# A change to a kernel

A Trainium2 kernel in raw Bass. Each change is traced through the code before it is run; then its result is given, and at the end why.

## The inputs

From the reference program:

~~~python
D_MODEL = 1024
BATCH = 1
SEQ = 512
DEPTH = 2
HEAD_DIM = 64
D_MIX = D_MODEL
M_HEADS = 4
M_CHUNK = 64
G_HEADS = 4
G_CHUNK = 64
CONV_K = 4
N_HEADS = 8
N_KV_HEADS = 2
N_GROUP = N_HEADS // N_KV_HEADS
CMP_BLOCK = 32
CMP_STRIDE = 16
CMP_HIDDEN = 256
SLC_BLOCK = 64
N_SELECTED = 16
WINDOW = 512
Q_BLOCK = 128
ROPE_THETA = 10000.0
D_FF = 2816
EPS = 1e-6
NEG = -1e30
BIG = 1e30
M_WIDTH = M_HEADS * HEAD_DIM
G_WIDTH = G_HEADS * HEAD_DIM
N_WIDTH = N_HEADS * HEAD_DIM
KV_WIDTH = N_KV_HEADS * HEAD_DIM
M_IN = 4 * M_WIDTH + 2 * M_HEADS
G_IN = 4 * G_WIDTH + 2 * G_HEADS
N_IN = N_WIDTH + 6 * KV_WIDTH + 3 * N_HEADS
IN_WIDTH = M_IN + G_IN + N_IN
kernel_name = 'hybrid_mlstm_gdn_nsa_macaron'
_drawn_inputs = setup_inputs
def setup_inputs(seed: int = 0) -> dict:
    key = jax.random.key(seed)
    ks = jax.random.split(key, 20)
    f32 = jnp.float32
    nrm = lambda k, shape, s: jax.random.normal(k, shape, f32) * s
    x = nrm(ks[0], (BATCH, SEQ, D_MODEL), 1.0)
    c = nrm(ks[1], (BATCH, D_MODEL), 1.0)
    ada_w = nrm(ks[2], (DEPTH, D_MODEL, 9 * D_MODEL), 0.5 * D_MODEL ** -0.5)
    ada_b = nrm(ks[3], (DEPTH, 9 * D_MODEL), 0.01)
    norm_w = 1.0 + nrm(ks[4], (DEPTH, 3, D_MODEL), 0.02)
    ffn_w_up = nrm(ks[5], (DEPTH, 2, D_MODEL, 2 * D_FF), D_MODEL ** -0.5)
    ffn_w_down = nrm(ks[6], (DEPTH, 2, D_FF, D_MODEL), D_FF ** -0.5)
    w_in = nrm(ks[7], (DEPTH, D_MODEL, IN_WIDTH), D_MODEL ** -0.5)
    w_out = nrm(ks[8], (DEPTH, D_MIX, D_MODEL), D_MIX ** -0.5)
    i_b = nrm(ks[9], (DEPTH, 1, M_HEADS), 0.01)
    f_b = 3.0 + nrm(ks[10], (DEPTH, 1, M_HEADS), 0.1)
    mlstm_gate_b = jnp.concatenate([i_b, f_b], axis=1)
    mlstm_norm_w = 1.0 + nrm(ks[11], (DEPTH, HEAD_DIM), 0.02)
    gdn_conv_w = nrm(ks[12], (DEPTH, CONV_K, 3 * G_WIDTH), CONV_K ** -0.5)
    gdn_a_log = jnp.log(jax.random.uniform(ks[13], (DEPTH, G_HEADS), f32, 1.0, 16.0))
    dt = jnp.exp(jax.random.uniform(ks[14], (DEPTH, G_HEADS), f32, math.log(1e-3), math.log(1e-1)))
    gdn_dt_bias = dt + jnp.log(-jnp.expm1(-dt))
    gdn_norm_w = 1.0 + nrm(ks[15], (DEPTH, HEAD_DIM), 0.02)
    nsa_qk_norm = 1.0 + nrm(ks[16], (DEPTH, 4, HEAD_DIM), 0.02)
    nsa_cmp_pos = nrm(ks[17], (DEPTH, 2, CMP_BLOCK, HEAD_DIM), 0.02)
    nsa_cmp_w1 = nrm(ks[18], (DEPTH, 2, CMP_BLOCK * HEAD_DIM, CMP_HIDDEN), (CMP_BLOCK * HEAD_DIM) ** -0.5)
    nsa_cmp_w2 = nrm(ks[19], (DEPTH, 2, CMP_HIDDEN, HEAD_DIM), CMP_HIDDEN ** -0.5)
    return {'x': x, 'c': c, 'ada_w': ada_w, 'ada_b': ada_b, 'norm_w': norm_w,
            'ffn_w_up': ffn_w_up, 'ffn_w_down': ffn_w_down, 'w_in': w_in, 'w_out': w_out,
            'mlstm_gate_b': mlstm_gate_b, 'mlstm_norm_w': mlstm_norm_w,
            'gdn_conv_w': gdn_conv_w, 'gdn_a_log': gdn_a_log, 'gdn_dt_bias': gdn_dt_bias,
            'gdn_norm_w': gdn_norm_w, 'nsa_qk_norm': nsa_qk_norm, 'nsa_cmp_pos': nsa_cmp_pos,
            'nsa_cmp_w1': nsa_cmp_w1, 'nsa_cmp_w2': nsa_cmp_w2}
def setup_inputs(seed=0):
    import zlib
    import numpy as np
    out = dict(_drawn_inputs(seed))
    spreads = {}
    factors = {'ada_b': 4.539,
     'norm_w': 5.795,
     'mlstm_norm_w': 58.288,
     'gdn_a_log': 2.956,
     'gdn_norm_w': 8.0,
     'nsa_qk_norm': 8.0,
     'nsa_cmp_pos': 8.0}
    for name, (base, spread) in spreads.items():
        noise = np.random.default_rng([zlib.crc32(name.encode()), seed]).standard_normal(out[name].shape)
        drawn = base * np.exp(spread * noise) if base else spread * noise
        out[name] = jnp.asarray(drawn.astype(out[name].dtype))
    for name, factor in factors.items():
        out[name] = (out[name] * factor).astype(out[name].dtype)
    return out
~~~

## The kernel

This version passes the check below. Parts that the changes do not touch are left out, as marked.

~~~python
from contextlib import ExitStack
import numpy as np
import concourse.bass as bass
# ... lines 4 to 9 stand in the diff
D_MODEL, SEQ, DEPTH = 1024, 512, 2
D_FF = 2816
HD = 64
KT = D_MODEL // P
TT = SEQ // P
FT = D_FF // P
EPS = 1e-6
NEG = -1e30
M_HEADS, G_HEADS, N_HEADS, N_KV = 4, 4, 8, 2
GROUP = N_HEADS // N_KV
# ... lines 20 to 32 left out
C_KWN = C_VS + KV_W
C_VWN = C_KWN + KV_W
C_NG = C_VWN + KV_W
TOK_W = C_NG + 3 * N_HEADS
N_PG = 8
PG = TOK_W // N_PG
N_CONV = 3 * G_HEADS * HD // P
# ... lines 40 to 51 stand in the diff
    CONST_W += _w
def constants():
    p, f = np.arange(P)[:, None], np.arange(P)[None, :]
    c = {}
    c["ident"] = (p == f)
    c["ones"] = np.ones((P, P))
    c["upper"] = (p <= f)
    c["decay_sel"] = np.concatenate([(p > f), -1.0 * (p <= f)], 1)
    c["ident2"] = np.concatenate([(p == f), (p == f)], 1)
    c["causal"] = np.concatenate([np.zeros((P, SEQ - P)), np.where(f <= p, 0.0, NEG)], 1)
# ... lines 62 to 66 left out
    half = HD // 2
# ... lines 68 to 86 left out
def at(t, i):
    dims = " ".join("xyz"[:len(t.shape) - 2])
    return t[:, bass.ds(i, 1)].rearrange(f"p a {dims} -> p (a {dims.split()[0]}) {' '.join(dims.split()[1:])}")
def dram(t, *idx):
    n = len(idx)
    v = t[tuple(bass.ds(i, 1) for i in idx)]
    lead = " ".join("abc"[:n])
    return v.rearrange(f"{lead} p n -> ({lead} p) n")
class Stage:
    def __init__(self, nc):
        self.nc, self.ctx, self.nums = nc, ExitStack(), []
    def __enter__(self):
        self.ctx.__enter__()
        return self
    def sem(self, name):
        s = self.ctx.enter_context(self.nc.semaphore(name, num=FIRST_SEM + len(self.nums)))
        self.nums.append(s.num)
# ... lines 104 to 111 stand in the diff
        return self.ctx.__exit__(*a)
def load_stage(nc, e, x_t, c_t, const):
    with Stage(nc) as st:
        loaded, = st.sems("loaded")
        with nc.Block() as block:
# ... lines 117 to 187 stand in the diff
        (self.squared, self.summed, self.rooted, self.scaled, self.ready) = st.sems(
            " ".join(f"{n}{tag}" for n in "squared sumsq_ready root_ready scaled h_ready".split()))
        self.rstd = st.sb("rstd" + tag, [P, SEQ])
        self.root = st.sb("root" + tag, [P, SEQ])
    def scalar(self, act):
        nc, e = self.nc, self.e
        for k in range(KT):
            nc.scalar.activation(e.h[:, k], e.x[:, k], ACT.Square).then_inc(self.squared, 1)
        act.wait_ge(self.summed, 1)
        nc.scalar.activation(self.root[:], e.bank[7][:], ACT.Sqrt, bias=e.eps[:, 0:1], scale=1.0 / D_MODEL).then_inc(self.rooted, 1)
        for k in range(KT):
            act.wait_ge(self.scaled, k + 1)
            nc.scalar.activation(e.h[:, k], e.h[:, k], ACT.Identity, scale=e.coef[:, self.sub, k:k + 1],
                                 bias=e.mod[:, 3 * self.sub * KT + k:3 * self.sub * KT + k + 1]).then_inc(self.ready, 1)
    def tensor(self, pe):
        for k in range(KT):
            pe.wait_ge(self.squared, k + 1)
            last = self.nc.tensor.matmul(self.e.bank[7][:], self.e.k("ones"), self.e.h[:, k], start=k == 0, stop=k == KT - 1)
        last.then_inc(self.summed, 1)
    def vector(self, dve):
        nc, e = self.nc, self.e
        dve.wait_ge(self.rooted, 1)
        nc.vector.reciprocal(self.rstd[:], self.root[:])
# ... lines 211 to 300 stand in the diff
        taps = st.sb("taps", [P, N_CONV, CONV_K])
        pad = st.sb("conv_pad", [P, 2, SEQ + CONV_K - 1])
        acc = st.sb("conv_acc", [P, 2, SEQ])
        with nc.Block() as block:
            @block.sync
            def _(sp):
                def load_tok(n, b):
                    sp.dma_start(wt[:, b].rearrange("p k n -> p (k n)"), dram(w_tok, L, n)).then_inc(tok_loaded[b], 16)
                def load_ch(n, b):
                    sp.dma_start(wc[:, b].rearrange("p k n -> p (k n)"), dram(w_conv, L, n)).then_inc(ch_loaded[b], 16)
                for b in range(2):
                    load_tok(b, b)
# ... lines 313 to 318 stand in the diff
                        load_tok(i * 2 + b, b)
                with sp.Fori(1, N_CONV // 2) as i:
# ... lines 321 to 326 stand in the diff
                pe.wait_ge(norm.ready, KT)
                with pe.Fori(0, N_PG // 2) as i:
                    for b in range(2):
                        pe.wait_ge(tok_loaded[b], i * 16 + 16)
                        for t in range(TT):
                            pe.wait_ge(odd_free if t % 2 else even_free, i * 4 + b * 2 + t // 2 + 1)
                            for k in range(KT):
                                last = nc.tensor.matmul(e.bank[t][:, 0:PG], e.h[:, k, t * P:(t + 1) * P], wt[:, b, k],
                                                        start=k == 0, stop=k == KT - 1)
                            last.then_inc(tok_ready, 1)
                with pe.Fori(0, N_CONV // 2) as i:
                    for b in range(2):
                        pe.wait_ge(ch_loaded[b], i * 16 + 16)
                        pe.wait_ge(padded, i * 2 + b + 1)
                        for k in range(KT):
                            last = nc.tensor.matmul(e.bank[4 + b][:], wc[:, b, k], e.h[:, k], start=k == 0, stop=k == KT - 1)
                        last.then_inc(ch_ready, 1)
            @block.scalar
            def _(act):
                act.sem_inc(even_free, 2)
                act.sem_inc(padded, 2)
                act.sem_inc(conv_out, 2)
                norm.scalar(act)
                with act.Fori(0, N_PG // 2) as i:
                    for b in range(2):
                        for t in (0, 2):
                            act.wait_ge(tok_ready, i * 8 + b * 4 + t + 1)
                            nc.scalar.activation(e.proj[:, t, bass.ds((i * 2 + b) * PG, PG)], e.bank[t][:, 0:PG],
                                                 ACT.Copy).then_inc(even_free, 1)
                act.wait_ge(pad_zero, 1)
                with act.Fori(0, N_CONV // 2) as i:
                    for b in range(2):
                        act.wait_ge(ch_ready, i * 2 + b + 1)
                        act.wait_ge(convolved, i * 2 + b + 1)
                        nc.scalar.activation(pad[:, b, CONV_K - 1:], e.bank[4 + b][:], ACT.Copy).then_inc(padded, 1)
                        act.wait_ge(convolved, i * 2 + b + 3)
                        nc.scalar.activation(at(e.conv, i * 2 + b), acc[:, b], ACT.Silu).then_inc(conv_out, 1)
            @block.vector
            def _(dve):
                dve.sem_inc(odd_free, 2)
                dve.sem_inc(convolved, 2)
                nc.vector.memset(pad[:, :, 0:CONV_K - 1], 0.0).then_inc(pad_zero, 1)
# ... lines 369 to 386 left out
def out_stage(nc, e, L, w_out):
    with Stage(nc) as st:
# ... lines 389 to 392 left out
        with nc.Block() as block:
            @block.sync
            def _(sp):
                for b in range(2):
                    sp.dma_start(wo[:, b].rearrange("p k n -> p (k n)"), dram(w_out, L, b)).then_inc(w_loaded[b], 16)
                with sp.Fori(1, KT // 2) as i:
                    for b in range(2):
                        sp.wait_ge(out_ready, i * 2 + b - 1)
                        sp.dma_start(wo[:, b].rearrange("p k n -> p (k n)"), dram(w_out, L, i * 2 + b)).then_inc(w_loaded[b], 16)
            @block.tensor
            def _(pe):
# ... lines 404 to 419 left out
            def _(act):
                for k in range(0, KT, 2):
                    act.wait_ge(turned, k + 1)
                    nc.scalar.activation(yt[:, k], e.bank[k % 4][:], ACT.Copy).then_inc(y_even, 1)
            @block.vector
            def _(dve):
# ... lines 426 to 429 left out
                with dve.Fori(0, KT // 2) as i:
                    for b in range(2):
                        dve.wait_ge(out_ready, i * 2 + b + 1)
                        xm = at(e.x, i * 2 + b)
# ... lines 434 to 437 left out
def mlstm_stage(nc, e, L, gate_b, head_norm_w):
    H = M_HEADS
    with Stage(nc) as st:
# ... lines 441 to 446 left out
        sb = lambda n, s: st.sb("m_" + n, s)
        gb = sb("gate_b", [P, 2 * H])
        nw = sb("norm_w", [P, 2 * HD])
# ... lines 450 to 471 left out
        with nc.Block() as block:
            @block.sync
            def _(sp):
                sp.dma_start(gb[:], dram(gate_b, L).broadcast_to([P, 2 * H])).then_inc(small, 16)
                sp.dma_start(nw[:], dram(head_norm_w, L).broadcast_to([P, 2 * HD])).then_inc(small, 16)
            @block.gpsimd
            def _(pool):
# ... lines 479 to 502 left out
            def _(act):
# ... lines 504 to 528 left out
            def _(pe):
# ... lines 530 to 538 left out
                nc.tensor.matmul(e.bank[0][:, TT * H:2 * TT * H], e.k("ones"), lf[:], start=True, stop=True).then_inc(cum_ready, 1)
                pe.wait_ge(cum_out, 1)
                with pe.Fori(0, H) as h:
# ... lines 542 to 552 left out
                    def turn(i):
# ... lines 554 to 577 left out
            def _(dve):
# ... lines 579 to 654 left out
def delta_stage(nc, e, L, g_decay, head_norm_w):
    H = G_HEADS
    W = H * P
    with Stage(nc) as st:
# ... lines 659 to 666 left out
        sb = lambda n, s: st.sb("g_" + n, s)
        gd = sb("decay", [P, 2 * H])
        nw = sb("norm_w", [P, 2 * HD])
# ... lines 670 to 673 left out
        raw = sb("raw", [P, 3 * H, HD])
# ... lines 675 to 699 left out
        with nc.Block() as block:
            @block.sync
            def _(sp):
                sp.dma_start(gd[:], dram(g_decay, L).broadcast_to([P, 2 * H])).then_inc(small, 16)
                sp.dma_start(nw[:], dram(head_norm_w, L).broadcast_to([P, 2 * HD])).then_inc(small, 16)
            @block.gpsimd
            def _(pool):
                pool.wait_ge(prepared, TT)
                for n in range(LEVELS):
                    for c in range(TT):
                        pool.wait_ge(t1_ready, n * TT + c)
                        m = e.k("levels")[:, n * P:(n + 1) * P].unsqueeze(1)
                        nc.gpsimd.tensor_tensor(h4(am[:, c]), h4(aT[:, c]), m.broadcast_to([P, H, P]), ALU.mult).then_inc(masked, 1)
            @block.scalar
            def _(act):
# ... lines 715 to 754 left out
            def _(pe):
# ... lines 756 to 788 left out
                with pe.Fori(0, LEVELS) as n:
# ... lines 790 to 796 left out
                    def join(c):
                        pe.wait_ge(t1_out, n * TT + c + 1)
                        if c >= 2:
                            pe.wait_ge(inverted, n * TT + c - 1)
                        for h in range(H):
                            hs = slice(h * P, (h + 1) * P)
                            mm(h4(e.bank[2 + 2 * (c % 2)][:])[:, h], t1[:, c, hs], xT[:, c, hs], start=True, stop=True)
                            last = mm(h4(e.bank[3 + 2 * (c % 2)][:])[:, h], xT[:, c, hs], t1[:, c, hs], start=True, stop=True)
                        last.then_inc(dx_ready, 1)
# ... lines 806 to 841 left out
            def _(dve):
# ... lines 843 to 857 left out
                with dve.Fori(0, TT) as c:
# ... lines 859 to 885 left out
                    col = lambda t: t[:, bass.ds(c, 1)].rearrange("p a h n -> p (a h) n")
# ... lines 887 to 941 left out
def nsa_stage(nc, e, L, qk_norm, cmp_pos, cmp_w1, cmp_w2):
    NQ, NK = N_HEADS, 2 * N_KV
    NH = NQ + NK
    NC = N_CMP
    PAIRS = CMP_BLOCK // 2
    HT = CMP_HIDDEN // P
    with Stage(nc) as st:
# ... lines 949 to 956 left out
        sb = lambda n, s: st.sb("n_" + n, s)
# ... lines 958 to 969 left out
        ks, kr = sb("kc_ss", [NC, N_KV]), sb("kc_rs", [NC, N_KV])
# ... lines 971 to 985 left out
        half = HD // 2
# ... lines 987 to 997 left out
        with nc.Block() as block:
            @block.sync
            def _(sp):
                sp.dma_start(qw[:].rearrange("p a d -> p (a d)"), dram(qk_norm, L).broadcast_to([P, 4 * HD])).then_inc(small, 16)
                sp.dma_start(pos[:].rearrange("p a b -> p (a b)"), dram(cmp_pos, L)).then_inc(small, 16)
                sp.dma_start(w1[:].rearrange("p a b c -> p (a b c)"), dram(cmp_w1, L)).then_inc(w1_loaded, 16)
                sp.dma_start(w2[:].rearrange("p a b c -> p (a b c)"), dram(cmp_w2, L)).then_inc(w2_loaded, 16)
            @block.gpsimd
            def _(pool):
                nc.gpsimd.memset(vcb[:], 0.0).then_inc(blk_zero, 1)
                nc.gpsimd.memset(cp[:], 0.0).then_inc(blk_zero, 1)
                pool.wait_ge(qk_out_v, NH // 2)
                pool.wait_ge(qk_out_a, NH // 2)
                with pool.Fori(0, GROUP) as g:
                    pool.wait_ge(score_ready, g * 16)
                    nc.gpsimd.tensor_copy(qs[:], qT[:].rearrange("p (k g) s -> p k g s", k=N_KV)[:, :, bass.ds(g, 1)].rearrange("p k a s -> p k (a s)")).then_inc(q_copied, 1)
            @block.scalar
            def _(act):
# ... lines 1016 to 1050 left out
            def _(pe):
# ... lines 1052 to 1104 left out
                with pe.Fori(0, GROUP) as g:
# ... lines 1106 to 1112 left out
                    def turn(j, t):
# ... lines 1114 to 1146 left out
            def _(dve):
# ... lines 1148 to 1246 left out
                with dve.Fori(0, GROUP) as g:
                    def mask_max(j):
                        for t in range(TT):
# ... lines 1250 to 1253 left out
                            v.tensor_tensor_reduce(sm[:, j % 2, t, 0:n], e.bank[t][:, 0:n], causal[:, SEQ - n:], 1.0, -3.0e38,
                                                   ALU.add, ALU.max, mx[:, j % 2, t:t + 1]).then_inc(masked, 1)
                        dve.drain()
                        v.tensor_scalar(nm[:, j % 2], mx[:, j % 2], -SCALE, None, ALU.mult).then_inc(max_ready, 1)
                    def finish(j):
# ... lines 1259 to 1266 left out
                        gate = ng[:, :, bass.ds((br + 1) * NQ + kv * GROUP + g, 1)].rearrange("p t a -> p (t a)")
# ... lines 1268 to 1273 left out
                        v.tensor_tensor(yh, yh, om[:], ALU.add).then_inc(combined, 1)
# ... lines 1275 to 1282 left out
def store_stage(nc, e, out):
    with Stage(nc) as st:
        stored, = st.sems("stored")
        with nc.Block() as block:
            @block.sync
            def _(sp):
                sp.dma_start(out, e.x[:].rearrange("p k n -> p (k n)")).then_inc(stored, 16)
                sp.wait_ge(stored, 16)
def decoder_kernel(nc, x_t, c_t, const, ada_w, ada_b, norm_w, w_up, w_down, w_tok, w_conv, conv_w, w_out,
                   m_gate_b, head_norm_w, g_decay, qk_norm, cmp_pos, cmp_w1, cmp_w2, out):
    with ExitStack() as ctx:
        def sb(name, shape):
            return ctx.enter_context(nc.sbuf_tensor(name, shape, F32))
        e = Env()
# ... lines 1297 to 1321 stand in the diff
        *lead, K, N = w.shape
        v = w.reshape(*lead, K // P, P, N // n, n)
        d = len(lead)
        return v.transpose(*range(d), d + 2, d + 1, d, d + 3).reshape(*lead, N // n, P, K // P * n)
    def cols(v):
        *lead, K = v.shape
        return np.moveaxis(v.reshape(*lead, K // P, P), -1, -2)
    o = {}
# ... lines 1330 to 1341 stand in the diff
    tok_cols = np.concatenate([w[:, :, :m_in], w[:, :, m_in + 3 * g_w:]], 2)
    o["w_tok"] = kpn(tok_cols, PG)
    o["w_conv"] = kpn(conv_cols, P)
    o["conv_w"] = a["gdn_conv_w"].transpose(0, 2, 1).reshape(DEPTH, N_CONV, P, CONV_K).transpose(0, 2, 1, 3).reshape(DEPTH, P, -1)
    o["w_out"] = kpn(a["w_out"], P)
    o["m_gate_b"] = a["mlstm_gate_b"].reshape(DEPTH, 1, -1)
    o["head_norm_w"] = np.stack([a["mlstm_norm_w"], a["gdn_norm_w"]], 1).reshape(DEPTH, 1, -1)
    o["g_decay"] = np.concatenate([a["gdn_a_log"], a["gdn_dt_bias"]], 1).reshape(DEPTH, 1, -1)
    o["qk_norm"] = a["nsa_qk_norm"].reshape(DEPTH, 1, -1)
# ... lines 1351 to 1366 left out
~~~

## The check

Each version is built for the chip and then run in the instruction-level simulator with its race detector on. The run must end, and the outputs must be finite and agree with the reference within bounds. A version can fail by a data race, a semaphore race, a deadlock, NaN or inf, wrong values, a read of memory that it has not written, or a refusal by the build. The simulator fills memory that was never written with NaN and refuses most reads of bytes that still belong to an earlier tile.

## Change 1, to the kernel above

~~~diff
--- before.py
+++ after.py
@@ -4,6 +4,7 @@
 import concourse.mybir as mybir
 from concourse.alu_op_type import AluOpType as ALU
 F32 = mybir.dt.float32
+F32R = mybir.dt.float32r
 ACT = mybir.ActivationFunctionType
 AX = mybir.AxisListType
 P = 128
@@ -40,12 +41,14 @@
 CONV_K = 4
 FIRST_SEM = 110
 LEVELS = 6
-ADA_CH = 18
-ADA_SLOTS = 3
+ADA_SLOTS = 4
+ADA_HEAD = 2 * KT
+ADA_UP, ADA_DOWN = 4, 3
 CONST_PARTS = [("ident", P), ("ones", P), ("upper", P), ("decay_sel", 2 * P), ("ident2", 2 * P),
                ("causal", SEQ), ("causal_t", P), ("level0", P), ("levels", LEVELS * P),
                ("cos", TT * HD), ("sin", TT * HD), ("cmp_cos", HD), ("cmp_sin", HD),
                ("cmp_mask", TT * N_CMP), ("cmp_any", TT)]
+BASE_W = 2 * P
 CONST_AT, CONST_W = {}, 0
 for _n, _w in CONST_PARTS:
     CONST_AT[_n] = (CONST_W, _w)
@@ -104,8 +107,8 @@
         return s
     def sems(self, names):
         return [self.sem(n) for n in names.split()]
-    def sb(self, name, shape):
-        return self.ctx.enter_context(self.nc.sbuf_tensor(name, shape, F32))
+    def sb(self, name, shape, dtype=F32):
+        return self.ctx.enter_context(self.nc.sbuf_tensor(name, shape, dtype))
     def __exit__(self, *a):
         if a[0] is None:
             self.nc.all_engine_barrier(sems_to_clear=range(min(self.nums), max(self.nums) + 1))
@@ -117,71 +120,105 @@
             @block.sync
             def _(sp):
                 sp.dma_start(e.x[:], x_t).then_inc(loaded, 16)
-                sp.dma_start(e.const[:], const).then_inc(loaded, 16)
+                sp.dma_start(e.base[:], const[:, 0:BASE_W]).then_inc(loaded, 16)
                 sp.dma_start(e.c[:], c_t).then_inc(loaded, 16)
                 sp.wait_ge(loaded, 48)
             @block.vector
             def _(dve):
                 nc.vector.memset(e.eps[:], EPS)
-def ada_stage(nc, e, L, tag, ada_w, ada_b, norm_w):
+def mod_tile(nc, dve, acc, w, csil):
+    nc.vector.tensor_scalar(acc, w[:, 0], csil[:, 0:1], None, ALU.mult)
+    for k in range(1, KT):
+        dve.drain()
+        last = nc.vector.scalar_tensor_tensor(acc, w[:, k], csil[:, k:k + 1], acc, ALU.mult, ALU.add)
+    return last
+def ada_stage(nc, e, L, ada_w, ada_b, norm_w):
     with Stage(nc) as st:
-        loaded = [st.sem(f"ada_loaded{b}{tag}") for b in range(ADA_SLOTS)]
-        small, c_ready, acc_ready, acc_free, summed, mod_ready, chain = st.sems(
-            " ".join(f"{n}{tag}" for n in "ada_small c_ready acc_ready acc_free summed mod_ready ada_chain".split()))
-        w = st.sb("ada_w_sb", [P, ADA_SLOTS, KT, 512])
-        acc = st.sb("ada_acc", [P, ADA_SLOTS, 512])
-        bias = st.sb("ada_bias", [P, 9 * KT])
-        nw = st.sb("norm_w_sb", [P, 3 * KT])
-        mod, csil = e.mod, e.csil
-        cols = e.bank[0]
+        small, c_ready = st.sems("ada_small c_ready")
+        loaded = [st.sem(f"ada_loaded{b}") for b in range(ADA_SLOTS)]
+        acc_ready, acc_free = st.sems("ada_acc_ready ada_acc_free")
+        w = st.sb("ada_w_sb", [P, ADA_SLOTS, 2, KT, P])
+        acc = st.sb("ada_acc", [P, ADA_SLOTS, P])
+        N = ADA_HEAD
         with nc.Block() as block:
             @block.sync
             def _(sp):
-                sp.dma_start(bias[:], dram(ada_b, L)).then_inc(small, 16)
-                sp.dma_start(nw[:], dram(norm_w, L)).then_inc(small, 16)
-                with sp.Fori(0, ADA_CH // ADA_SLOTS) as i:
-                    for b in range(ADA_SLOTS):
-                        sp.wait_ge(acc_ready, i * ADA_SLOTS + b + 1)
-                        sp.dma_start(w[:, b].rearrange("p k n -> p (k n)"),
-                                     dram(ada_w, L, i * ADA_SLOTS + b)).then_inc(loaded[b], 16)
+                sp.dma_start(e.mod_b[:], dram(ada_b, L)).then_inc(small, 16)
+                sp.dma_start(e.nw[:], dram(norm_w, L)).then_inc(small, 16)
+                for n in range(0, N, 2):
+                    b = (n // 2) % ADA_SLOTS
+                    if n // 2 >= ADA_SLOTS:
+                        sp.wait_ge(acc_ready, n - 2 * ADA_SLOTS + 2)
+                    sp.dma_start(w[:, b].rearrange("p t k n -> p t (k n)"),
+                                 ada_w[bass.ds(L, 1), n:n + 2].rearrange("a t p n -> p (a t) n")).then_inc(loaded[b], 16)
             @block.scalar
             def _(act):
-                nc.scalar.activation(csil[:], e.c[:], ACT.Silu).then_inc(c_ready, 1)
+                nc.scalar.activation(e.csil[:], e.c[:], ACT.Silu).then_inc(c_ready, 1)
             @block.vector
             def _(dve):
-                dve.sem_inc(acc_ready, ADA_SLOTS)
                 dve.wait_ge(c_ready, 1)
-                with dve.Fori(0, ADA_CH // ADA_SLOTS) as i:
-                    for b in range(ADA_SLOTS):
-                        dve.wait_ge(loaded[b], i * 16 + 16)
-                        dve.wait_ge(acc_free, i * ADA_SLOTS + b + 1)
-                        nc.vector.tensor_scalar(acc[:, b], w[:, b, 0], csil[:, 0:1], None, ALU.mult)
-                        for k in range(1, KT):
-                            dve.drain()
-                            last = nc.vector.scalar_tensor_tensor(acc[:, b], w[:, b, k], csil[:, k:k + 1], acc[:, b],
-                                                                  ALU.mult, ALU.add)
-                        last.then_inc(acc_ready, 1)
+                for n in range(N):
+                    b = (n // 2) % ADA_SLOTS
+                    dve.wait_ge(loaded[b], (n // 2 // ADA_SLOTS) * 16 + 16)
+                    if n >= ADA_SLOTS:
+                        dve.wait_ge(acc_free, n - ADA_SLOTS + 1)
+                    mod_tile(nc, dve, acc[:, n % ADA_SLOTS], w[:, b, n % 2], e.csil).then_inc(acc_ready, 1)
                 dve.wait_ge(small, 32)
-                dve.wait_ge(summed, 1)
-                nc.vector.tensor_tensor(mod[:], cols[:, 0:9 * KT], bias[:], ALU.add)
-                dve.drain()
-                for s in range(3):
-                    v = mod[:, (3 * s + 1) * KT:(3 * s + 2) * KT]
-                    nc.vector.scalar_tensor_tensor(e.coef[:, s], v, 1.0, nw[:, s * KT:(s + 1) * KT], ALU.add, ALU.mult)
-                    g = mod[:, (3 * s + 2) * KT:(3 * s + 3) * KT]
-                    nc.vector.tensor_scalar(e.gate[:, s], g, 1.0 if s == 1 else 0.5, None, ALU.mult)
+                dve.wait_ge(acc_free, N)
+                nc.vector.tensor_tensor(e.mod[:, 0:N], e.bank[0][:, 0:N], e.mod_b[:, 0:N], ALU.add)
+                dve.drain()
+                nc.vector.scalar_tensor_tensor(e.coef[:, 0], e.mod[:, KT:2 * KT], 1.0, e.nw[:, 0:KT], ALU.add, ALU.mult)
             @block.tensor
             def _(pe):
-                pe.sem_inc(acc_free, ADA_SLOTS)
-                with pe.Fori(0, ADA_CH // ADA_SLOTS) as i:
-                    for b in range(ADA_SLOTS):
-                        pe.wait_ge(acc_ready, i * ADA_SLOTS + b + 1 + ADA_SLOTS)
-                        for m in range(4):
-                            last = nc.tensor.matmul(cols[:, bass.ds((i * ADA_SLOTS + b) * 4 + m, 1)],
-                                                    acc[:, b, m * P:(m + 1) * P], e.k("ones")[:, 0:1],
-                                                    start=True, stop=True)
-                        last.then_inc(acc_free, 1)
-                pe.drain().then_inc(summed, 1)
+                for n in range(N):
+                    pe.wait_ge(acc_ready, n + 1)
+                    nc.tensor.matmul(e.bank[0][:, n:n + 1], acc[:, n % ADA_SLOTS], e.k("ones")[:, 0:1],
+                                     start=True, stop=True).then_inc(acc_free, 1)
+class SplitNorm:
+    def __init__(self, nc, e, st, sub, tag, scratch):
+        self.nc, self.e, self.sub = nc, e, sub
+        (self.squared, self.summed, self.rooted, self.scaled, self.high, self.full, self.ready) = st.sems(
+            " ".join(f"{n}{tag}" for n in "squared sumsq_ready root_ready scaled h_hi_ready h_full_ready h_ready".split()))
+        self.root, self.rstd = scratch
+        self.hi = st.sb("h_hi" + tag, [P, KT, SEQ], F32R)
+        self.lo = st.sb("h_lo" + tag, [P, KT, SEQ], F32R)
+    def affine(self, k):
+        return self.e.coef[:, self.sub, k:k + 1], self.e.mod[:, 3 * self.sub * KT + k:3 * self.sub * KT + k + 1]
+    def scalar(self, act):
+        nc, e = self.nc, self.e
+        for k in range(KT):
+            nc.scalar.activation(e.h[:, k], e.x[:, k], ACT.Square).then_inc(self.squared, 1)
+        act.wait_ge(self.summed, 1)
+        nc.scalar.activation(self.root, e.bank[7][:], ACT.Sqrt, bias=e.eps[:, 0:1], scale=1.0 / D_MODEL).then_inc(self.rooted, 1)
+        for k in range(KT):
+            act.wait_ge(self.scaled, k + 1)
+            coef, shift = self.affine(k)
+            nc.scalar.activation(self.hi[:, k], e.h[:, k], ACT.Identity, scale=coef, bias=shift).then_inc(self.high, 1)
+    def gpsimd(self, pool):
+        for k in range(KT):
+            pool.wait_ge(self.high, k + 1)
+            coef, shift = self.affine(k)
+            self.nc.gpsimd.tensor_scalar(self.e.h[:, k], self.e.h[:, k], coef, shift, ALU.mult, ALU.add).then_inc(self.full, 1)
+    def tensor(self, pe):
+        for k in range(KT):
+            pe.wait_ge(self.squared, k + 1)
+            last = self.nc.tensor.matmul(self.e.bank[7][:], self.e.k("ones"), self.e.h[:, k], start=k == 0, stop=k == KT - 1)
+        last.then_inc(self.summed, 1)
+    def vector(self, dve):
+        nc, e = self.nc, self.e
+        dve.wait_ge(self.rooted, 1)
+        nc.vector.reciprocal(self.rstd, self.root)
+        dve.drain()
+        for k in range(KT + 1):
+            if k < KT:
+                nc.vector.tensor_tensor(e.h[:, k], e.x[:, k], self.rstd, ALU.mult).then_inc(self.scaled, 1)
+            if k:
+                dve.wait_ge(self.full, k)
+                nc.vector.tensor_tensor(self.lo[:, k - 1], e.h[:, k - 1], self.hi[:, k - 1].bitcast(F32), ALU.subtract).then_inc(self.ready, 1)
+def product(nc, out, w_hi, w_lo, x_hi, x_lo, first, last):
+    nc.tensor.matmul(out, w_hi, x_hi, start=first, stop=False)
+    nc.tensor.matmul(out, w_hi, x_lo, start=False, stop=False)
+    return nc.tensor.matmul(out, w_lo, x_hi, start=False, stop=last)
 class Norm:
     def __init__(self, nc, e, st, sub, tag):
         self.nc, self.e, self.sub = nc, e, sub
@@ -211,90 +248,236 @@
         dve.drain()
         for k in range(KT):
             nc.vector.tensor_tensor(e.h[:, k], e.x[:, k], self.rstd[:], ALU.mult).then_inc(self.scaled, 1)
-def ffn_stage(nc, e, L, which, w_up, w_down):
+def ffn_stage(nc, e, L, which, w_up, w_down, ada_w):
     sub, tag = 2 * which, f"_f{which}"
     names = lambda text: " ".join(n + tag for n in text.split())
+    FH = FT // 2
+    ada = which == 0
+    UP, DOWN = FT // 2, KT // 2
+    MOD_REST = 9 * KT - ADA_HEAD
+    assert UP * ADA_UP + DOWN * ADA_DOWN == MOD_REST
     with Stage(nc) as st:
-        up_loaded = [st.sem(f"up_loaded{b}{tag}") for b in range(2)]
-        down_loaded = [st.sem(f"down_loaded{b}{tag}") for b in range(2)]
-        gate_ready, up_ready, silu_ready, hidden_ready, down_ready, down_free = st.sems(
-            names("gate_ready up_ready silu_ready hidden_ready down_ready down_free"))
-        norm = Norm(nc, e, st, sub, tag)
-        hidden = st.sb("hidden" + tag, [P, FT, SEQ])
-        wu = st.sb("w_up_sb" + tag, [P, 2, KT, 2, P])
-        wd = st.sb("w_down_sb" + tag, [P, 2, FT, P])
+        raw_loaded = [st.sem(f"raw_loaded{b}{tag}") for b in range(2)]
+        (high_ready, split_ready, gate_ready, up_ready, silu_ready, product_ready, hidden_high, hidden_ready,
+         down_high, down_split, half_ready, down_ready) = st.sems(
+            names("high_ready split_ready gate_ready up_ready silu_ready product_ready hidden_high hidden_ready "
+                  "down_high down_split half_ready down_ready"))
+        down_free = st.sem("down_free" + tag)
+        if ada:
+            mod_loaded = [st.sem(f"mod_loaded{b}") for b in range(ADA_SLOTS)]
+            mod_acc, mod_sums = st.sems("mod_acc mod_sums")
+            acc = st.sb("mod_acc_sb", [P, ADA_SLOTS, P])
         sg = st.sb("silu_sb" + tag, [P, 2, SEQ])
+        norm = SplitNorm(nc, e, st, sub, tag, (sg[:, 0], sg[:, 1]))
+        prod = st.sb("product_sb" + tag, [P, 2, SEQ])
+        hid_hi = st.sb("hidden_hi" + tag, [P, FT, SEQ], F32R)
+        hid_lo = st.sb("hidden_lo" + tag, [P, FT, SEQ], F32R)
+        raw = st.sb("w_raw" + tag, [P, 2, FH * P])
+        parts = st.sb("w_parts" + tag, [P, 4 * 2 * KT * P], F32R)
+        up = parts[:].rearrange("p (b s h n) -> p b s h n", b=2, s=2, h=2)
+        down = parts[:, 0:4 * FH * P].rearrange("p (b h n) -> p b h n", b=2, h=2)
+        aw = e.h[:].rearrange("p k n -> p (k n)").rearrange("p (b k m) -> p b k m", b=ADA_SLOTS, k=KT)
         with nc.Block() as block:
             @block.sync
             def _(sp):
                 def load_up(n, b):
-                    sp.dma_start(wu[:, b].rearrange("p k g m -> p (k g m)"), dram(w_up, L * 2 + which, n)).then_inc(up_loaded[b], 16)
-                def load_down(m, b):
-                    sp.dma_start(wd[:, b].rearrange("p f m -> p (f m)"), dram(w_down, L * 2 + which, m)).then_inc(down_loaded[b], 16)
-                for b in range(2):
-                    load_up(b, b)
-                with sp.Fori(1, FT // 2) as i:
-                    for b in range(2):
-                        sp.wait_ge(up_ready, i * 2 + b - 1)
-                        load_up(i * 2 + b, b)
-                for b in range(2):
-                    load_down(b, b)
-                with sp.Fori(1, KT // 2) as i:
-                    for b in range(2):
-                        sp.wait_ge(down_ready, i * 2 + b - 1)
-                        load_down(i * 2 + b, b)
+                    sp.dma_start(raw[:, b, 0:KT * P], dram(w_up, L * 2 + which, n)).then_inc(raw_loaded[b], 16)
+                def load_down(n, b):
+                    sp.dma_start(raw[:, b], dram(w_down, L * 2 + which, n)).then_inc(raw_loaded[b], 16)
+                def load_mod(n, b):
+                    sp.dma_start(aw[:, b].rearrange("p k m -> p (k m)"), dram(ada_w, L, n + ADA_HEAD)).then_inc(mod_loaded[b], 16)
+                for q in range(2):
+                    load_up(q, q)
+                for q in range(2):
+                    sp.wait_ge(split_ready, q + 1)
+                    load_up(2 + q, q)
+                if ada:
+                    sp.wait_ge(norm.ready, KT)
+                    for b in range(ADA_SLOTS):
+                        load_mod(b, b)
+                with sp.Fori(1, UP) as i:
+                    for q in range(4):
+                        sp.wait_ge(split_ready, i * 4 + q - 1)
+                        load_up(i * 4 + q, q % 2)
+                        if ada:
+                            sp.wait_ge(mod_acc, (i - 1) * ADA_UP + q + 1)
+                            load_mod(i * ADA_UP + q, q)
+                for q in range(2):
+                    sp.wait_ge(split_ready, 4 * UP - 1 + q)
+                    load_down(q, q)
+                for q in range(2):
+                    sp.wait_ge(down_split, q + 1)
+                    load_down(2 + q, q)
+                if ada:
+                    for q in range(ADA_DOWN):
+                        sp.wait_ge(mod_acc, UP * ADA_UP - ADA_UP + q + 1)
+                        load_mod(UP * ADA_UP + q, q)
+                with sp.Fori(1, DOWN) as i:
+                    for q in range(4):
+                        sp.wait_ge(down_split, i * 4 + q - 1)
+                        load_down(i * 4 + q, q % 2)
+                        if ada and q < ADA_DOWN:
+                            sp.wait_ge(mod_acc, UP * ADA_UP + (i - 1) * ADA_DOWN + q + 1)
+                            load_mod(UP * ADA_UP + i * ADA_DOWN + q, q)
+            @block.gpsimd
+            def _(pool):
+                norm.gpsimd(pool)
             @block.tensor
             def _(pe):
+                def mod_sum(bank, col, n, s):
+                    pe.wait_ge(mod_acc, n + 1)
+                    nc.tensor.matmul(bank[:, bass.ds(col, 1)], acc[:, s], e.k("ones")[:, 0:1],
+                                     start=True, stop=True).then_inc(mod_sums, 1)
+                pe.sem_inc(gate_ready, 2)
+                pe.sem_inc(up_ready, 2)
+                if ada:
+                    pe.sem_inc(mod_sums, ADA_SLOTS)
                 norm.tensor(pe)
-                pe.wait_ge(norm.ready, KT)
-                with pe.Fori(0, FT // 2) as i:
+                with pe.Fori(0, UP) as i:
                     for b in range(2):
-                        pe.wait_ge(up_loaded[b], i * 16 + 16)
-                        pe.wait_ge(hidden_ready, i * 2 + b + 1)
+                        n = i * 2 + b
+                        pe.wait_ge(product_ready, n + 1)
                         for side, done in ((0, gate_ready), (1, up_ready)):
+                            pe.wait_ge(split_ready, n * 2 + side + 1)
                             for k in range(KT):
-                                last = nc.tensor.matmul(e.bank[2 * b + side][:], wu[:, b, k, side], e.h[:, k],
-                                                        start=k == 0, stop=k == KT - 1)
+                                if b == 0 and side == 0:
+                                    pe.wait_ge(norm.ready, k + 1)
+                                ks = slice(k * P, (k + 1) * P)
+                                last = product(nc, e.bank[2 * b + side][:], up[:, b, side, 0, ks], up[:, b, side, 1, ks],
+                                               norm.hi[:, k], norm.lo[:, k], k == 0, k == KT - 1)
                             last.then_inc(done, 1)
-                pe.wait_ge(hidden_ready, FT + 2)
-                with pe.Fori(0, KT // 2) as i:
+                        if ada:
+                            for q in (2 * b, 2 * b + 1):
+                                mod_sum(e.bank[6], i * ADA_UP + q, i * ADA_UP + q, q)
+                with pe.Fori(0, DOWN) as i:
                     for b in range(2):
-                        pe.wait_ge(down_loaded[b], i * 16 + 16)
-                        pe.wait_ge(down_free, i * 2 + b + 1)
-                        for f in range(FT):
-                            last = nc.tensor.matmul(e.bank[4 + b][:], wd[:, b, f], hidden[:, f],
-                                                    start=f == 0, stop=f == FT - 1)
-                        last.then_inc(down_ready, 1)
+                        m = i * 2 + b
+                        pe.wait_ge(down_free, m + 1)
+                        for half in range(2):
+                            pe.wait_ge(down_split, m * 2 + half + 1)
+                            pe.wait_ge(hidden_ready, (half + 1) * FH)
+                            for f in range(FH):
+                                fs, ff = slice(f * P, (f + 1) * P), half * FH + f
+                                last = product(nc, e.bank[4 + b][:], down[:, half, 0, fs], down[:, half, 1, fs],
+                                               hid_hi[:, ff], hid_lo[:, ff], ff == 0, ff == FT - 1)
+                            last.then_inc(down_ready if half else half_ready, 1)
+                    if ada:
+                        for q in range(ADA_DOWN):
+                            mod_sum(e.bank[7], i * ADA_DOWN + q, i * ADA_DOWN + q + UP * ADA_UP, q)
             @block.scalar
             def _(act):
                 norm.scalar(act)
-                with act.Fori(0, FT // 2) as i:
-                    for b in range(2):
-                        act.wait_ge(gate_ready, i * 2 + b + 1)
-                        act.wait_ge(hidden_ready, i * 2 + b + 1)
-                        nc.scalar.activation(sg[:, b], e.bank[2 * b][:], ACT.Silu).then_inc(silu_ready, 1)
+                def round_up(n, b):
+                    for side, used in ((0, gate_ready), (1, up_ready)):
+                        act.wait_ge(raw_loaded[side], n * 16 + 16)
+                        act.wait_ge(used, n + 1)
+                        nc.scalar.activation(up[:, b, side, 0], raw[:, side, 0:KT * P], ACT.Copy).then_inc(high_ready, 1)
+                def silu(n, b, hi):
+                    act.wait_ge(gate_ready, n + 1 + 2)
+                    act.wait_ge(product_ready, n + 1)
+                    nc.scalar.activation(sg[:, b], e.bank[2 * b][:], ACT.Silu).then_inc(silu_ready, 1)
+                    act.wait_ge(product_ready, n + 1 + 2)
+                    nc.scalar.activation(hi, prod[:, b], ACT.Copy).then_inc(hidden_high, 1)
+                def round_down(n, half, m):
+                    act.wait_ge(raw_loaded[half], (m + FT + 1) * 16)
+                    act.wait_ge(down_ready if half else half_ready, m)
+                    nc.scalar.activation(down[:, half, 0], raw[:, half], ACT.Copy).then_inc(down_high, 1)
+                act.sem_inc(hidden_high, 2)
+                round_up(0, 0)
+                with act.Fori(0, UP - 1) as i:
+                    round_up(i * 2 + 1, 1)
+                    silu(i * 2, 0, at(hid_hi, i * 2))
+                    round_up(i * 2 + 2, 0)
+                    silu(i * 2 + 1, 1, at(hid_hi, i * 2 + 1))
+                round_up(FT - 1, 1)
+                for b in range(2):
+                    silu(FT - 2 + b, b, hid_hi[:, FT - 2 + b])
+                act.wait_ge(up_ready, FT + 2)
+                with act.Fori(0, KT) as m:
+                    for half in range(2):
+                        round_down(m * 2 + half, half, m)
             @block.vector
             def _(dve):
-                dve.sem_inc(hidden_ready, 2)
+                dve.sem_inc(product_ready, 2)
                 dve.sem_inc(down_free, 2)
                 norm.vector(dve)
-                with dve.Fori(0, FT // 2) as i:
+                v = nc.vector
+                def split_up(n, b):
+                    for side in range(2):
+                        dve.wait_ge(high_ready, n * 2 + side + 1)
+                        v.tensor_tensor(up[:, b, side, 1], raw[:, side, 0:KT * P], up[:, b, side, 0].bitcast(F32), ALU.subtract).then_inc(split_ready, 1)
+                def hidden(n, b, hi, lo):
+                    dve.wait_ge(up_ready, n + 1 + 2)
+                    dve.wait_ge(silu_ready, n + 1)
+                    dve.wait_ge(hidden_high, n + 1)
+                    v.tensor_tensor(prod[:, b], e.bank[2 * b + 1][:], sg[:, b], ALU.mult).then_inc(product_ready, 1)
+                    dve.wait_ge(hidden_high, n + 1 + 2)
+                    v.tensor_tensor(lo, prod[:, b], hi.bitcast(F32), ALU.subtract).then_inc(hidden_ready, 1)
+                def mod(n, s, turn):
+                    if ada:
+                        dve.wait_ge(mod_loaded[s], turn * 16 + 16)
+                        dve.wait_ge(mod_sums, n + 1)
+                        mod_tile(nc, dve, acc[:, s], aw[:, s], e.csil).then_inc(mod_acc, 1)
+                def split_down(n, half):
+                    dve.wait_ge(down_high, n + 1)
+                    v.tensor_tensor(down[:, half, 1], raw[:, half], down[:, half, 0].bitcast(F32), ALU.subtract).then_inc(down_split, 1)
+                def add_to_x(m, b, xm, gate):
+                    dve.wait_ge(down_ready, m + 1)
+                    v.scalar_tensor_tensor(xm, e.bank[4 + b][:], gate, xm, ALU.mult, ALU.add).then_inc(down_free, 1)
+                split_up(0, 0)
+                with dve.Fori(0, UP - 1) as i:
                     for b in range(2):
-                        dve.wait_ge(up_ready, i * 2 + b + 1)
-                        dve.wait_ge(silu_ready, i * 2 + b + 1)
-                        nc.vector.tensor_tensor(at(hidden, i * 2 + b), e.bank[2 * b + 1][:], sg[:, b], ALU.mult).then_inc(hidden_ready, 1)
-                with dve.Fori(0, KT // 2) as i:
+                        n = i * 2 + b
+                        split_up(n + 1, 1 - b)
+                        for q in (2 * b, 2 * b + 1):
+                            mod(i * ADA_UP + q, q, i)
+                        hidden(n, b, at(hid_hi, n), at(hid_lo, n))
+                split_up(FT - 1, 1)
+                for b in range(2):
+                    for q in (2 * b, 2 * b + 1):
+                        mod((UP - 1) * ADA_UP + q, q, UP - 1)
+                    n = FT - 2 + b
+                    hidden(n, b, hid_hi[:, n], hid_lo[:, n])
+                if ada:
+                    done = UP * ADA_UP
+                    dve.wait_ge(mod_sums, done + ADA_SLOTS)
+                    v.tensor_tensor(e.mod[:, ADA_HEAD:ADA_HEAD + done], e.bank[6][:, 0:done], e.mod_b[:, ADA_HEAD:ADA_HEAD + done], ALU.add)
+                    dve.drain()
+                    v.tensor_scalar(e.gate[:, 0], e.mod[:, 2 * KT:3 * KT], 0.5, None, ALU.mult)
+                    dve.drain()
+                for half in range(2):
+                    split_down(half, half)
+                with dve.Fori(0, DOWN - 1) as i:
                     for b in range(2):
-                        dve.wait_ge(down_ready, i * 2 + b + 1)
-                        xm = at(e.x, i * 2 + b)
-                        nc.vector.scalar_tensor_tensor(xm, e.bank[4 + b][:], e.gate[:, sub, bass.ds(i * 2 + b, 1)], xm,
-                                                       ALU.mult, ALU.add).then_inc(down_free, 1)
-def proj_stage(nc, e, L, w_tok, w_conv, conv_w):
+                        m = i * 2 + b
+                        split_down(m * 2 + 2, 0)
+                        add_to_x(m, b, at(e.x, m), e.gate[:, sub, bass.ds(m, 1)])
+                        if b:
+                            mod(i * ADA_DOWN + 1 + UP * ADA_UP + 1, 1, i + UP)
+                        split_down(m * 2 + 3, 1)
+                        mod(i * ADA_DOWN + 2 * b + UP * ADA_UP + 1, 2 * b, i + UP)
+                m = KT - 2
+                split_down(m * 2 + 2, 0)
+                add_to_x(m, 0, e.x[:, m], e.gate[:, sub, m:m + 1])
+                split_down(m * 2 + 3, 1)
+                for q in range(ADA_DOWN):
+                    mod((DOWN - 1) * ADA_DOWN + q + UP * ADA_UP + 1, q, DOWN - 1 + UP)
+                add_to_x(KT - 1, 1, e.x[:, KT - 1], e.gate[:, sub, KT - 1:KT])
+                if ada:
+                    done = UP * ADA_UP
+                    dve.wait_ge(mod_sums, MOD_REST + ADA_SLOTS)
+                    v.tensor_tensor(e.mod[:, ADA_HEAD + done:], e.bank[7][:, 0:MOD_REST - done], e.mod_b[:, ADA_HEAD + done:], ALU.add)
+                    dve.drain()
+                    for s in (1, 2):
+                        vec = lambda j: e.mod[:, (3 * s + j) * KT:(3 * s + j + 1) * KT]
+                        v.scalar_tensor_tensor(e.coef[:, s], vec(1), 1.0, e.nw[:, s * KT:(s + 1) * KT], ALU.add, ALU.mult)
+                        v.tensor_scalar(e.gate[:, s], vec(2), 1.0 if s == 1 else 0.5, None, ALU.mult)
+def proj_stage(nc, e, L, const, w_tok, w_conv, conv_w):
     with Stage(nc) as st:
         tok_loaded = [st.sem(f"tok_loaded{b}") for b in range(2)]
         ch_loaded = [st.sem(f"ch_loaded{b}") for b in range(2)]
-        small, tok_ready, even_free, odd_free, ch_ready, padded, convolved, conv_out, pad_zero = st.sems(
-            "taps_loaded tok_ready even_free odd_free ch_ready padded convolved conv_out pad_zero")
+        const_loaded, small, tok_ready, even_free, odd_free, ch_ready, padded, convolved, conv_out, pad_zero = st.sems(
+            "const_loaded taps_loaded tok_ready even_free odd_free ch_ready padded convolved conv_out pad_zero")
         norm = Norm(nc, e, st, 1, "_p")
         wt = st.sb("w_tok_sb", [P, 2, KT, PG])
         wc = st.sb("w_conv_sb", [P, 2, KT, P])
@@ -313,6 +496,7 @@
                 sp.dma_start(taps[:].rearrange("p n k -> p (n k)"), dram(conv_w, L)).then_inc(small, 16)
                 for b in range(2):
                     load_ch(b, b)
+                sp.dma_start(e.const[:], const[:, BASE_W:]).then_inc(const_loaded, 16)
                 with sp.Fori(1, N_PG // 2) as i:
                     for b in range(2):
                         sp.wait_ge(tok_ready, (i * 2 + b - 1) * TT)
@@ -321,6 +505,7 @@
                     for b in range(2):
                         sp.wait_ge(ch_ready, i * 2 + b - 1)
                         load_ch(i * 2 + b, b)
+                sp.wait_ge(const_loaded, 16)
             @block.tensor
             def _(pe):
                 norm.tensor(pe)
@@ -1297,25 +1482,30 @@
         e.x = sb("x", [P, KT, SEQ])
         e.h = sb("h", [P, KT, SEQ])
         e.y = e.h[:].rearrange("p k n -> p (k n)").rearrange("p (t n) -> p t n", t=TT)
-        e.const = sb("const", [P, CONST_W])
-        e.k = lambda n: e.const[:, CONST_AT[n][0]:CONST_AT[n][0] + CONST_AT[n][1]]
+        e.base = sb("const_base", [P, BASE_W])
+        def const_part(name):
+            start, width = CONST_AT[name]
+            return e.base[:, start:start + width] if start < BASE_W else e.const[:, start - BASE_W:start - BASE_W + width]
+        e.k = const_part
         e.c, e.csil = sb("c", [P, KT]), sb("c_silu", [P, KT])
         e.mod, e.coef, e.gate = sb("mod", [P, 9 * KT]), sb("coef", [P, 3, KT]), sb("gate", [P, 3, KT])
+        e.mod_b, e.nw = sb("mod_bias", [P, 9 * KT]), sb("norm_w_sb", [P, 3 * KT])
         e.eps = sb("eps", [P, 1])
         e.bank = [ctx.enter_context(nc.psum_tensor(f"bank{i}", [P, 512], F32)) for i in range(8)]
         load_stage(nc, e, x_t, c_t, const)
         with nc.Fori(0, DEPTH) as L:
-            ada_stage(nc, e, L, "", ada_w, ada_b, norm_w)
-            ffn_stage(nc, e, L, 0, w_up, w_down)
+            ada_stage(nc, e, L, ada_w, ada_b, norm_w)
+            ffn_stage(nc, e, L, 0, w_up, w_down, ada_w)
             with ExitStack() as mix:
                 e.proj = mix.enter_context(nc.sbuf_tensor("proj", [P, TT, TOK_W], F32))
+                e.const = mix.enter_context(nc.sbuf_tensor("const_sb", [P, CONST_W - BASE_W], F32))
                 e.conv = mix.enter_context(nc.sbuf_tensor("conv", [P, N_CONV, SEQ], F32))
-                proj_stage(nc, e, L, w_tok, w_conv, conv_w)
+                proj_stage(nc, e, L, const, w_tok, w_conv, conv_w)
                 mlstm_stage(nc, e, L, m_gate_b, head_norm_w)
                 delta_stage(nc, e, L, g_decay, head_norm_w)
                 nsa_stage(nc, e, L, qk_norm, cmp_pos, cmp_w1, cmp_w2)
             out_stage(nc, e, L, w_out)
-            ffn_stage(nc, e, L, 1, w_up, w_down)
+            ffn_stage(nc, e, L, 1, w_up, w_down, ada_w)
         store_stage(nc, e, out)
 def laid_out(a):
     def kpn(w, n):
@@ -1330,12 +1520,13 @@
     o["x_t"] = a["x"][0].T.reshape(KT, P, SEQ).transpose(1, 0, 2).reshape(P, -1)
     o["c_t"] = cols(a["c"][0])
     o["const"] = constants()
-    o["ada_w"] = kpn(a["ada_w"], 512)
+    o["ada_w"] = kpn(a["ada_w"], P)
     o["ada_b"] = cols(a["ada_b"])
     o["norm_w"] = cols(a["norm_w"].reshape(DEPTH, 3 * D_MODEL))
     up = a["ffn_w_up"].reshape(2 * DEPTH, KT, P, 2, FT, P)
-    o["w_up"] = up.transpose(0, 4, 2, 1, 3, 5).reshape(2 * DEPTH, FT, P, -1)
-    o["w_down"] = kpn(a["ffn_w_down"].reshape(2 * DEPTH, D_FF, D_MODEL), P)
+    o["w_up"] = up.transpose(0, 4, 3, 2, 1, 5).reshape(2 * DEPTH, 2 * FT, P, -1)
+    down = a["ffn_w_down"].reshape(2 * DEPTH, 2, FT // 2, P, KT, P)
+    o["w_down"] = down.transpose(0, 4, 1, 3, 2, 5).reshape(2 * DEPTH, 2 * KT, P, -1)
     w = a["w_in"]
     m_in, g_w = 4 * M_W + 2 * M_HEADS, G_HEADS * HD
     conv_cols = w[:, :, m_in:m_in + 3 * g_w]
~~~

### Trace

1. Hunks in order.
 - `F32R` is added; constants `ADA_SLOTS = 4`, `ADA_HEAD = 16`, `ADA_UP, ADA_DOWN = 4, 3`, `BASE_W = 256`; `Stage.sb` takes a dtype.
 - Of the constants, `load_stage` loads only `e.base`. `ada_stage` is unrolled over 16 tiles (`w`, `acc`, bank 0).
 - `SplitNorm` and `product` are new: `hi`/`lo` in F32R, bank 7, a pool step on `e.h`.
 - `ffn_stage` is rewritten: `raw`, `parts`, `hid_hi`, `hid_lo`, `prod`, `sg`; banks 0 to 5 for products, 6 and 7 for mod sums; `aw` aliases `e.h`.
 - `proj_stage` loads `e.const`, now allocated inside `mix`; `e.mod_b` and `e.nw` become global.
 - Host layouts of `ada_w`, `w_up` and `w_down` change.

2. Space in FFN 0, bytes per partition.
 - `x`, `h`, `hi`, `lo`: 4·16384 = 65536. `base`: 1024. `acc`: 2048. `sg` and `prod`: 8192.
 - `hid_hi` and `hid_lo`: 2·45056 = 90112. `raw`: 2·1408·4 = 11264. `parts`: 8192·4 = 32768.
 - Small tensors: 32+32+288+96+96+288+96+4 = 932.
 - Total 211876. The Trainium skill (SBUF) gives 224 KiB minus 16 KiB of scratch, about 208 KiB = 212992. There is room by about 1,000 bytes, enough for `eps` to be padded. The mixer's peak grows by 384 bytes for `mod_b` and `nw`; its full total cannot be formed.

3. Layouts. `w_up` becomes (2·DEPTH, FT·2, P, KT·P), so tile n·2+side is [p, (k m)], matching `raw[:, b, 0:KT * P]` and the slices `ks`. `w_down` becomes (KT·2, P, 11·128), tile m·2+half, matching `fs`. `kpn(a["ada_w"], P)` gives 72 tiles, and column n of the sum matches `cols(ada_b)`. In `"a t p n -> p (a t) n"`, `a` has size 1; `dram` also merges size-1 leading dims with a foreign stride. Shapes agree.

4. `ada_stage`. For n = 8, SP waits `acc_ready` ≥ 8-8+2 = 2, so tiles 0 and 1 have left slot 0. DVE waits `loaded[b]` ≥ 32 at n = 8. `acc_free` ≥ n-3 frees slot n%4. After `acc_free` ≥ 16, DVE reads 16 columns of bank 0. Each `start=True` clears bits of the bank but not data, and nothing accumulates across columns. `mod_tile` drains between dependent steps. `small` is waited at its full 32.

5. `SplitNorm`. Can DVE overwrite the squares too early? It waits `rooted`, which follows `summed`, the last square matmul. ACT writes `hi` after `scaled`; pool overwrites `h[:, k]` after `high`; DVE subtracts after `full`. The in-place pool operation is SBUF only. `root` and `rstd` lie in `sg`: the first `silu` waits `gate_ready` ≥ 3, after PE has passed `pe.wait_ge(norm.ready, k + 1)` for k = 7, when DVE has finished with `rstd`. Both aliases close.

6. The `aw` alias of `e.h`. SP issues the first mod loads after `sp.wait_ge(norm.ready, KT)`. That count implies every ACT, pool and DVE use of `h`, and the square matmuls preceded it. PE thereafter reads `norm.hi` and `norm.lo`, not `h`. No overlap.

7. Raw and split slots in the up loop. At i = 1, q = 0, SP waits `split_ready` ≥ 3: tiles 0 to 2 are split, and slot 0 held tile 2. The final trip i = 10, q = 3 waits ≥ 42, covering tile 41, for tile 43. ACT's high part writes `up[:, b, side, 0]` after `used` ≥ n+1; with the two primed counts this means product n-2 is complete. DVE writes the low part after `high_ready`. PE waits `split_ready` ≥ 2n+side+1. `raw_loaded[side]` ≥ 16(n+1) has one DMA in flight at a time, since each reload follows the split of its predecessor.

8. Can the interleaving of engines block? Trip 0:
 - ACT: `round_up(0)`, `round_up(1)` (gate count 2, primed), `silu(0)`.
 - DVE: `split_up(0)`, `split_up(1)`, mods 0 and 1, `hidden(0)`. PE's product 0 needs only splits 1 and 2.
 - SP at i = 1: load 4 after split 3, then `mod_acc` ≥ 1; load 5, then `mod_acc` ≥ 2. Both mods precede `split_up(2)`, which needs loads 4 and 5.
 - q = 2 waits split 5, then `mod_acc` ≥ 3; DVE runs mod 2 after `split_up(2)` and before it needs loads 6 and 7.
 General trip: mod 4i waits `mod_sums` ≥ 4i+1, including four primed, so tile 4(i-1) is summed; PE does that after block 2(i-1). The last trip, outside the loop, uses mods 40 to 43 with turn 10. No cycle.

9. Product and hidden buffers. `silu` waits `product_ready` ≥ n+1 before reusing `sg`, and ≥ n+3 before reading `prod`. DVE waits `hidden_high` ≥ n+1 before rewriting `prod`, and ≥ n+3 before subtracting `hi`. PE waits `product_ready` ≥ n+1 before reusing its two banks; that product follows `silu_ready`. Banks are ordered.

10. Does the down phase overwrite live up parts? ACT waits `up_ready` ≥ 24, all 22 up products, before `round_down`; DVE's low writes follow `down_high`. `down` needs 5632 of 8192 elements. `round_down` waits `half_ready` or `down_ready` ≥ m before replacing a half. Raw counts are (m+23)·16: 368 for m = 0, 480 for m = 7, right after 22 up loads per slot. Reload of `raw` waits splits 43 and 44.

11. Down order. DVE performs splits 0 and 1, then split 2 once `half_ready` = 1, `add_to_x(0)`, split 3, mod 44; split 4, `add_to_x(1)`, mod 45, split 5, mod 46. SP issues load 4 before awaiting `mod_acc` 45, load 5 before 46, load 6 after split 5 and before 47. Each mod precedes the split whose load it gates. PE sums mods 44 to 46 after down product 1, which DVE needs earlier. This also runs through without a cycle.

12. Is the extra `+ 1` in the down `mod` calls a wrong count? With three slots, tile t replaces t-3. The call waits `mod_sums` ≥ t+2; four are primed, so t-2 sums are done, tiles 0 to t-3. It is exactly the required count. Turns 11 to 14 match `mod_loaded` 192 to 240. The last tile is 44+11 = 55, dram index 71.

13. Modulation readiness. Bank 6 is read after `mod_sums` ≥ 48, meaning 44 sums. `e.gate[:, 0]` is written and drained before `add_to_x`. Bank 7 then takes columns 0 to 11; ACT's square-root read of it ended long before. Columns 60 to 71 are added after ≥ 60. `coef` and `gate` 1 and 2 are finished before the stage barrier. FFN 1 uses sub 2 and skips `mod`.

14. Operands and precision. Both operands of every `product` matmul are F32R and were written as F32R by ACT or DVE; outputs are fp32 PSUM, one bank. The low part carries the rounding loss, so three products retain nearly fp32 precision. DVE reads at most one PSUM tensor per instruction. Groups in banks 0 to 5 never share a bank with the mod sums.

15. Constants. `ident` and `ones` are in `e.base`, so FFN and the norm matmuls need no `e.const`. It is reloaded each layer inside `proj_stage`, with `sp.wait_ge(const_loaded, 16)` before the barrier, ahead of the mixers. The constant used by `out_stage` is in left-out lines; its transposes naturally take `ident`, but this is not settled.

16. No fault follows from the printed lines. The riskiest new access is the mod weight DMA over `e.h`, closed by `sp.wait_ge(norm.ready, KT)` and per-slot `mod_acc` waits. Residual risk lies in the margin of about 1,000 bytes and in F32R builder rules. The forecast is a pass.

Verdict before the run: it passes the check (chance of passing: 83 in 100).

### Result

The version passed the check.

## Why change 1 passed

A near version deadlocked:

~~~text
DeadlockException: Deadlock detected!
simulate(): machine quiescent with 6 timeline(s) still parked — deadlock:
  Core 0: DVE waits for ACT, ACT waits for SP, SP waits for DVE.
  The program has branches, so an instruction said to be still to come may never run.
  Core 0: DVE is stuck at I-1644 (TensorTensor, kernel.py:423): down_high_f0 (Sem120) is 5 and must be >= 6. ACT I-1309 (Activation, kernel.py:384) adds 1 on each pass of its loop, and ACT is stuck in that loop at I-1311; 1 more instruction would add to it.
[cut]
~~~

From that version to this one:

~~~diff
--- before.py
+++ after.py
@@ -453,7 +453,8 @@
                         split_down(m * 2 + 2, 0)
                         add_to_x(m, b, at(e.x, m), e.gate[:, sub, bass.ds(m, 1)])
+                        if b:
+                            mod(i * ADA_DOWN + 1 + UP * ADA_UP + 1, 1, i + UP)
                         split_down(m * 2 + 3, 1)
-                    for q in range(ADA_DOWN):
-                        mod(i * ADA_DOWN + q + UP * ADA_UP + 1, q, i + UP)
+                        mod(i * ADA_DOWN + 2 * b + UP * ADA_UP + 1, 2 * b, i + UP)
                 m = KT - 2
                 split_down(m * 2 + 2, 0)
~~~

The place most easily broken is the down loop's refill chain. SP issues `load_down` and `load_mod` in one program order, so an unmet `mod_acc` wait also holds back the next down tile.

At i = 1, q = 0, SP waits for `down_split` ≥ 3, issues tile 4, then waits for `mod_acc` ≥ 45, which is mod 44. Tile 5 is issued only after that. DVE must therefore finish mod 44 before `split_down(5, 1)`.

The near version ran all three mods after both b passes, so mod 44 stood behind split 5. The message fits: `down_high_f0` "is 5 and must be >= 6", so tiles 0 to 4 were rounded and tile 5 was not. DVE waits for ACT, ACT for SP, and SP for DVE. The printed part does not name SP's wait, but the code leaves only `mod_acc` ≥ 45: tile 4 was loaded, tile 5 was not, and the other wait between them, `down_split` ≥ 4, was met, since DVE had passed split 4.

In the passing version `mod(i * ADA_DOWN + 2 * b + UP * ADA_UP + 1, 2 * b, i + UP)` runs mod 44 after split 3. The `if b:` call runs mod 45 before split 5, and mod 46 follows split 5, ahead of split 6. Mods 44, 45 and 46 gate tiles 5, 6 and 7, so each precedes the split that needs its tile. The rule comes from the code's own waits; the message confirms the cycle.

On a chip. No chip run of this version is shown, and a pass in the simulator leaves that open.

The trace in hindsight. Step 11 decided it: it set DVE's order against SP's waits and checked that each mod precedes the split whose load it gates, which is what the near version broke.

Step 11, "load 6 after split 5": by the step's own numbering from 0, `down_split` ≥ 5 means splits 0 to 4, so load 6 follows split 4.

Step 12, "tile t replaces t-3": tiles 44, 45 and 46 replace 40, 41 and 42, four back. For them the wait, though called "exactly the required count", is one higher than needed; from 47 on the statement holds.

The result settles for the build and simulator the margin of about 1,000 bytes, the F32R operands, and the doubt of step 15, which rested on left-out lines. Step 3 assumed how `dram` lays out strides.

To carry over. When one queue issues two refill streams in a fixed order, list for each wait the loads standing behind it, and check that the consumer meets that wait before it needs any of those loads.
